# A change to a kernel

A Trainium2 kernel in raw Bass. Each change is traced through the code before it is run; then its result is given, and at the end why.

## The inputs

From the reference program:

~~~python
D_MODEL = 1024
BATCH = 1
SEQ = 256
DEPTH = 2
M_HEADS = 4
M_HEAD_DIM = 256
M_WIDTH = M_HEADS * M_HEAD_DIM
M_CHUNK = 128
CONV_WIDTH = 5
ATT_SLOTS = 8
ATT_HEAD_DIM = 64
ATT_PATTERNS = ((128, 1), (512, 4), (2048, 16))
N_PATTERNS = 3
ATT_HEADS = ATT_SLOTS * N_PATTERNS
ATT_WIDTH = ATT_HEADS * ATT_HEAD_DIM
ATT_OUT = ATT_SLOTS * ATT_HEAD_DIM
D_FF = -(-8 * D_MODEL // (3 * 256)) * 256
DN_ALPHA = (2 * DEPTH) ** 0.25
DN_BETA = (8 * DEPTH) ** -0.25
LN_EPS = 1e-5
NEG = -1e30
IN_SECTIONS = (2 * M_WIDTH, M_WIDTH, M_WIDTH, 4 * M_HEADS, 3 * ATT_WIDTH, 2 * D_MODEL)
N_IN = sum(IN_SECTIONS)
SSM_HEAD_DIM = 64
SSM_HEADS = D_MODEL // SSM_HEAD_DIM
SSM_WIDTH = SSM_HEADS * SSM_HEAD_DIM
SSM_GROUPS = 2
SSM_STATE = 128
SSM_CONV = 7
SSM_CHUNK = 128
ATTN_HEAD_DIM = 64
ATTN_HEADS = D_MODEL // ATTN_HEAD_DIM
ATTN_KV_HEADS = ATTN_HEADS // 4
ATTN_WIDTH = ATTN_HEADS * ATTN_HEAD_DIM
KV_WIDTH = ATTN_KV_HEADS * ATTN_HEAD_DIM
WINDOW = 128
ATTN_BLOCK = 128
def setup_inputs(seed=0):
    out = dict(first_inputs(seed))
    for name, value in second_inputs(seed + 1).items():
        if name != "x":
            out[name + "_2"] = value
    return out
def setup_inputs(seed=0):
    import zlib
    import numpy as np
    out = dict(_drawn_inputs(seed))
    spreads = {}
    factors = {'conv_w': 3.649,
     'conv_b': 64.0,
     'gn_w': 32.603,
     'b_ada': 3.549,
     'conv_b_2': 3.745,
     'attn_sink_2': 8.0,
     'ffn_conv_b_2': 8.0}
    for name, (base, spread) in spreads.items():
        noise = np.random.default_rng([zlib.crc32(name.encode()), seed]).standard_normal(out[name].shape)
        drawn = base * np.exp(spread * noise) if base else spread * noise
        out[name] = __import__('jax').numpy.asarray(drawn.astype(out[name].dtype))
    for name, factor in factors.items():
        out[name] = (out[name] * factor).astype(out[name].dtype)
    return out
~~~

## The kernel

This version passes the check below. Parts that the changes do not touch are left out, as marked.

~~~python
from contextlib import ExitStack
import math
import numpy as np
import concourse.bass as bass
from concourse import mybir
F32 = mybir.dt.float32
F32R = mybir.dt.float32r
ACT = mybir.ActivationFunctionType
ALU = mybir.AluOpType
AX = mybir.AxisListType.X
P = 128
T = 256
TT = T // P
D = 1024
KT = D // P
DEPTH = 2
PAIR = 2 * P
CHUNK = KT * PAIR
# ... lines 19 to 22 left out
MH, MD = 4, 256
# ... lines 24 to 30 left out
RING = 3
SPLIT = 2
HALF = CHUNK // 2
AHEAD = SPLIT
# ... lines 35 to 37 left out
BANKS = 4
WBUF = 4
LOG_EXP = "natural_log_exp_and_others"
V_ADA, V_NEXT, V_CW = 0, 6 * KT, 8 * KT
V_CB = V_CW + TAPS1 * 2 * KT
V_GN = V_CB + 2 * KT
V_LN1G, V_LN1B, V_LN2G, V_LN2B = (V_GN + KT * n for n in range(1, 5))
V_QS = V_LN2B + KT
V_END = V_QS + NPAT * SLOTS // 2
# ... lines 47 to 67 left out
def plan_first():
    ada = [("ada", i) for i in range(KT, 3 * KT)]
# ... lines 70 to 98 left out
    for i in range(FP + 1):
        if i < FP:
            plan += [("w1", i), ("w3", i)] + [("h", 4)] * (i == 0)
        if i >= 1:
            plan += [("w2", i - 1)]
        if i < 4:
            plan += [ada[3 * KT // 2 + i]]
        if 2 <= i < 2 + KT:
            plan += [("ada_next", i - 2)]
# ... lines 108 to 113 stand in the diff
         if kind != "ada_next" or l + 1 < DEPTH]
CHUNKS1 = [s for s in PLAN1 if s[0] in WEIGHTED]
MAIN1 = [s for s in CHUNKS1 if s[0] not in MODULATION]
HELD1 = [("w2", FP * l + FP - 1) for l in range(DEPTH - 1)] + [("wo", 4 * l + 3) for l in range(DEPTH)]
ROTATED1 = [s for s in PLAN1 if s[0] in ROTATING + ("ml_values", "ml_turn")]
def keep_busy(pe, out, ident, count):
    for _ in range(count):
        pe.matmul(out[:, 0:P], ident[:], ident[:], start=True, stop=True)
def turn_idle(pe, out, ident, count):
    for b in range(count):
        pe.transpose(out[:, b * P:(b + 1) * P], ident[:], ident[:])
def first_block(nc, ctx, A, hT, k):
    def sb(name, shape, dtype=F32):
        return ctx.enter_context(nc.sbuf_tensor(name, shape, dtype))
    def sem(name):
        return ctx.enter_context(nc.semaphore(name))
    ones_d, ident, eps, one = k["ones_d"], k["ident"], k["eps"], k["one"]
    vsum = k["vsum"]
    PB, MB = k["PB"], k["MB"]
    raw, w_hi, w_lo, u_hi, u_lo, weights_at = (k[n] for n in ("raw", "w_hi", "w_lo", "u_hi", "u_lo", "weights_at"))
    vecs = sb("vec", [P, DEPTH, V_END])
    wgate = sb("wgate", [P, DEPTH, KT, 16])
    wgate_hi = sb("wgate_hi", [P, KT, 16], F32R)
    wgate_lo = sb("wgate_lo", [P, KT, 16], F32R)
    bgate = sb("bgate", [16, DEPTH])
    mod1, mod = k["mod1"], sb("mod", [P, 6 * KT])
    fold = sb("fold", [P, 2, KT])
    rstd = sb("rstd", [P, T])
    lnv = sb("lnv", [P, T])
# ... lines 143 to 147 left out
    dots = sb("dots", [P, 2])
    def column(name, shape, at):
        return nc.alloc_sbuf_tensor_at(name, shape, F32, offset=k["ones1_at"] + at)
    ecol = column("ecol", [P, TT, 2, MH], 64)
    scale = column("head_scale", [P, TT, 2], 128)
# ... lines 153 to 164 left out
    ctx.enter_context(nc.sbuf_tensor("area1", [P, (106 * KB + 512 + area - nc.sbuf_base) // 4], F32))
    def place(name, shape, at, dtype=F32):
        shift = 0 if at < 60 else 128 if name.startswith("uP") else 512 if at >= 76 else 0
        return nc.alloc_sbuf_tensor_at(name, shape, dtype, offset=area + at * KB + shift)
# ... lines 169 to 182 left out
    gate = place("gate", [MH, 4, T], 76)
# ... lines 184 to 193 left out
    cen = place("cen", [P, KT, T], 76)
    S = place("S", [P, 2, 2, 2 * T], 76)
# ... lines 196 to 200 left out
    sq = place("sq", [P, KT, T], 92)
# ... lines 202 to 205 left out
    s_landed = [sem(f"weights_landed{i}") for i in range(RING)]
    s_used = sem("weights_used")
    s_hi = sem("weights_rounded")
    s_lo_dve = sem("weights_rest_by_vector")
    s_dot = sem("modulation_products_summed")
    s_gw_hi = sem("gate_weights_rounded")
    s_gw_lo = sem("gate_weights_rest")
    s_uf = sem("u_float_ready")
    s_uh = sem("u_rounded")
# ... lines 215 to 221 left out
    s_small = sem("small_landed")
    s_one = sem("ones_row_ready")
    s_ada = sem("modulation_ready")
    s_dve = sem("dve_step")
    s_act = sem("act_step")
    s_u = sem("u_ready")
    s_uP = sem("regrouped_u_ready")
    s_pre = sem("residual_ready")
# ... lines 230 to 239 left out
    s_gt = sem("gates_projected")
# ... lines 241 to 281 left out
    NB = [MB, PB]
    def local(step):
        kind, N = step
        return kind, N, *divmod(N, COUNT1[kind])
    def held(l, i):
        step = ("w2", FP * l - 1) if i == 0 else ("wo", 4 * l + 3)
# ... lines 288 to 291 left out
        return (kind, N) in HELD1 or kind == "wa" and N % 4 == 3
# ... lines 293 to 300 left out
        kind, N, l, i = local(step)
# ... lines 302 to 308 left out
    def raw_half(step, half):
        return raw[:, CHUNKS1.index(step) % RING, half * HALF:(half + 1) * HALF]
    def part(w, step, half):
        return w[:, MAIN1.index(step) % SPLIT, half * HALF:(half + 1) * HALF]
    def subtract(eng, step, half):
        eng.wait_ge(s_hi, 2 * MAIN1.index(step) + half + 1)
        eng.tensor_tensor(part(w_lo, step, half), raw_half(step, half), part(w_hi, step, half).bitcast(F32),
                          ALU.subtract).then_inc(s_lo_dve, 1)
# ... lines 317 to 322 left out
    def await_raw(sp, c):
        last = CHUNKS1[c]
        if last[0] in MODULATION:
            sp.wait_ge(s_ada, ADAS.index(last) + 1)
        else:
            sp.wait_ge(s_lo_dve, rests(last, 1))
    def load_raw(sp, c):
        sp.dma_start(raw[:, c % RING, :], A["stream1"][c]).then_inc(s_landed[c % RING], 16)
# ... lines 331 to 355 stand in the diff
                sp.wait_ge(k["s_rowc"], 1)
                sp.dma_start(k["bias_rows"], k["bias_row"][:]).then_inc(k["s_rowd"], 16)
            if c >= RING:
                await_raw(sp, c - RING)
            load_raw(sp, c)
            if c >= RING and CHUNKS1[c - RING][0] == "qk" and CHUNKS1[c - RING][1] % 8 == 5:
                l = CHUNKS1[c - RING][1] // 8
                sp.wait_ge(s_gs, l + 1)
                for g in range(4):
                    sp.dma_start(gate[:, g, :], gflat[MH * g:MH * (g + 1), :]).then_inc(s_gd, 16)
    def tensor(pe):
        def split(step, half):
            pe.wait_ge(s_lo_dve, rests(step, half))
# ... lines 369 to 374 left out
        def product(out, w, x, start=True, stop=True, **kw):
            passes = [(w[0], x[0]), (w[0], x[1]), (w[1], x[0])]
# ... lines 377 to 379 left out
        def project(step, x, parts=None):
            out = bank(step)
            for half in range(2):
                hi, lo = (w.rearrange("p (k n) -> p k n", k=KT) for w in split(step, half))
                for kt in range(KT):
                    if parts and kt in parts:
                        pe.wait_ge(*parts[kt])
# ... lines 387 to 396 stand in the diff
                pe.wait_ge(s_u, ready + kt + 1)
                for half in range(2):
                    m = product(out[:, half * T:(half + 1) * T], (hi[:, half, kt, :], lo[:, half, kt, :]),
                                (x[0][:, kt, :], x[1][:, kt, :]), kt == 0 and half == 0, kt == KT - 1,
                                skip_group_check=True)
                    if kt == KT - 1:
                        m.then_inc(s_used, 1)
        def project_tokens(step, x):
# ... lines 405 to 413 left out
            m.then_inc(s_used, 2)
# ... lines 415 to 440 left out
        def attention_values(l, n):
# ... lines 442 to 446 left out
            for b in range(4):
                g, s = ((0, b) if b < 2 else (b - 1, j))
                for odd in range(2):
                    f = (g * SLOTS + 2 * pair + odd) * AD
                    m = pe.matmul(MB[2][AD * odd:AD * odd + AD, 0:P], vA[:, s, f:f + AD],
                                  PT[:, odd, b // 2, b % 2 * P:(b % 2 + 1) * P], start=b == 0, stop=b == 3,
                                  skip_group_check=True)
                    if b == 3:
                        m.then_inc(s_av, 1)
        def sum_features(l, i, first):
            for kt in range(first, first + 2):
                pe.wait_ge(s_pre, 16 * l + 8 * i + kt + 1)
                m = pe.matmul(NB[i][0][:, 0:T], ones_d[:], hT[:, kt, :], start=kt == 0, stop=kt == KT - 1)
# ... lines 460 to 465 stand in the diff
                    m = product(MB[0][0:4 * MH, 0:T], (wgate_hi[:, kt, :], wgate_lo[:, kt, :]),
                                (u_hi[:, kt, :], u_lo[:, kt, :]), kt == 0, kt == KT - 1)
# ... lines 468 to 474 stand in the diff
                    pe.wait_ge(s_rows, 2 * l + 1)
                    for tt in range(TT):
                        for d in range(2):
                            at = (tt * 2 + d) * MH
                            m = pe.transpose(MB[3][:, at:at + MH], gsrc[:, d, tt * P:(tt + 1) * P],
                                             ident[0:MH, 0:MH])
# ... lines 481 to 581 left out
            elif kind == "w2":
                pe.wait_ge(s_hid, N + 1)
                parts = [split(step, kt) for kt in range(2)] if i == FP - 1 else ()
                for b in range(4) if i == FP - 1 else ():
                    for n in (2 * b, 2 * b + 1):
                        for kt, (hi, lo) in enumerate(parts):
                            m = product(MB[b][:, n % 2 * T:(n % 2 + 1) * T],
                                        (hi[:, n * P:(n + 1) * P], lo[:, n * P:(n + 1) * P]),
                                        (hid_hi[:, 2 * i + kt, :], hid_lo[:, 2 * i + kt, :]), False, kt == 1,
                                        skip_group_check=True)
# ... lines 592 to 597 left out
                for kt in range(2) if i < FP - 1 else ():
# ... lines 599 to 601 left out
                    for n in range(KT):
                        m = product(MB[n // 2][:, n % 2 * T:(n % 2 + 1) * T],
# ... lines 604 to 606 left out
                                    skip_group_check=True)
                    m.then_inc(s_used, 1)
    def scalar(act):
        steps = k["act_steps"]
        def link(ins):
            steps[0] += 1
            ins.then_inc(s_act, 1)
            act.wait_ge(s_act, steps[0])
        def result(step):
            act.wait_ge(s_used, done(step))
            return turn(step)
        def round_weights(n, halves=(0, 1)):
            if n >= len(MAIN1):
                return
            step = MAIN1[n]
            c = CHUNKS1.index(step)
            act.wait_ge(s_landed[c % RING], 16 * (c // RING + 1))
            for half in halves:
                if n >= SPLIT:
                    act.wait_ge(s_used, 2 * (n - SPLIT) + half + 1)
                act.activation(part(w_hi, step, half), raw_half(step, half), ACT.Copy).then_inc(s_hi, 1)
        for step in PLAN1:
            kind, N, l, i = local(step)
            if step in MAIN1 and not is_held(kind, N):
# ... lines 631 to 643 stand in the diff
                        round_weights(n, (1,))
                if N == 0:
                    act.activation(sel_m[0:32, :], ident[0:32, 0:MH], ACT.Copy).then_inc(s_sel, 1)
                    act.activation(sel_m[32:STACK, :], ident[32:STACK, 32:STACK], ACT.Copy).then_inc(s_sel, 1)
                if i == 0:
                    act.activation(one4, one[0:MH, 0:1].to_broadcast([MH, T]), ACT.Copy).then_inc(s_one, 1)
            elif kind == "gate_rows":
# ... lines 651 to 655 left out
                act.activation(lsg[:], lsg[:], ACT.Ln, bias=one[0:MH, :]).then_inc(s_lsg, 1)
            elif kind == "qk":
# ... lines 658 to 660 left out
                for half in range(2):
                    tile = 2 * i + half
                    act.activation(sth[i % 2][:, half, :], PB[b][:, half * T:(half + 1) * T], ACT.Identity,
                                   scale=conv_w(l, pad, tile), bias=vecs[:, l, V_CB + tile:V_CB + tile + 1])
                act.activation(zc[:, i % 2, :, pad:pad + T], PB[b][:].rearrange("p (a t) -> p a t", a=2),
                               ACT.Copy).then_inc(s_zc, 1)
            elif kind == "qk_silu":
                act.wait_ge(s_cacc, N + 1)
                act.activation(qkT[:, 2 * i:2 * i + 2, :], sth[i % 2][:], ACT.Silu).then_inc(s_qk, 1)
                if i == 6:
                    act.wait_ge(s_rows, 2 * l + 2)
                    act.wait_ge(s_pk0, l + 1)
                    act.activation(peaks[0:MH, :, :], rows[:, :, 0, :], ACT.Copy).then_inc(s_pkh, 1)
            elif kind == "v":
                b = result(step)
                for tt in range(TT):
                    ins = act.activation(vM[:, tt, i * T:(i + 1) * T], PB[b][:, tt * T:(tt + 1) * T], ACT.Copy,
                                         accum_out=vsum[:, tt, i, 1:2])
                ins.then_inc(s_v, 1)
            elif kind in ("aq", "ak", "av"):
# ... lines 681 to 685 left out
                else:
                    for half in range(2):
                        dst = qkA[:, 2 * n + half, :].rearrange("p (j a b) -> p j a b", j=2, b=2)
                        src = regrouped(PB[b][:, half * T:(half + 1) * T])
                        scale = vecs[:, l, V_QS + 2 * n + half:V_QS + 2 * n + half + 1] if kind == "aq" else 1.0
# ... lines 691 to 700 left out
            elif kind == "ml_centre":
                for tt in range(TT):
                    act.wait_ge(s_mcen, 2 * N + tt + 1)
                    ins = act.activation(hsq[:, tt, :], htok[:, N % 2, tt, :], ACT.Square,
                                         accum_out=spread[:, tt:tt + 1])
# ... lines 706 to 708 left out
                for tt in range(TT):
                    ins = act.activation(htok[:, N % 2, tt, :], htok[:, N % 2, tt, :], ACT.Copy,
                                         scale=inv[:, tt:tt + 1])
# ... lines 712 to 742 left out
            elif kind == "att_e":
# ... lines 744 to 746 left out
                for odd in range(2):
                    ins = act.activation(S[:, b, odd, :], S[:, b, odd, :], ACT.Exp, bias=nmx[:, b, odd:odd + 1],
                                         accum_out=den[:, b, odd:odd + 1])
# ... lines 750 to 782 left out
    def vector(dve):
# ... lines 784 to 791 left out
        def modulate(step):
            kind, N, l, i = local(step)
            n, c = ADAS.index(step) + 1, CHUNKS1.index(step)
            dve.wait_ge(s_landed[c % RING], 16 * (c // RING + 1))
            at, to = (V_ADA, mod) if kind == "ada" else (V_NEXT, mod1)
            for half in range(2):
                w = raw_half(step, half)
                dve.tensor_tensor_reduce(out=w, in0=w, in1=k["cact"][:], scale=1.0, scalar=0.0, op0=ALU.mult,
                                         op1=ALU.add, accum_out=dots[:, half:half + 1]).then_inc(s_dot, 1)
            dve.wait_ge(s_dot, 2 * n)
            dve.tensor_tensor(to[:, 2 * i:2 * i + 2], dots[:], vecs[:, l, at + 2 * i:at + 2 * i + 2],
                              ALU.add).then_inc(s_ada, 1)
            dve.wait_ge(s_ada, n)
        def rest_weights(n, halves=(0, 1)):
            if n < len(MAIN1):
                first = CHUNKS1.index(MAIN1[n - 1]) + 1 if n else 0
                for c in range(first, CHUNKS1.index(MAIN1[n])) if 1 in halves else ():
                    modulate(CHUNKS1[c])
                for half in halves:
                    subtract(dve, MAIN1[n], half)
        def halves(ap):
            return ap.rearrange("p (a t) -> p a t", a=2)
        def scale_and_shift(vec, g, b, part):
            r = rstd[:].rearrange("p (o t) -> p o t", o=1).to_broadcast([P, part.stop - part.start, T])
            link(dve.tensor_tensor(cen[:, part, :], cen[:, part, :], r, ALU.mult))
            for kt in range(part.start, part.stop):
                ins = dve.tensor_scalar(hT[:, kt, :], cen[:, kt, :], vec[:, g + kt:g + kt + 1],
                                        vec[:, b + kt:b + kt + 1], ALU.mult, ALU.add)
            link(ins)
        for step in PLAN1:
            kind, N, l, i = local(step)
            if step in MAIN1 and not is_held(kind, N):
                for n in due(MAIN1, step):
# ... lines 825 to 831 stand in the diff
                    if kt:
                        dve.wait_ge(s_uh, 8 * N + kt)
                        dve.scalar_tensor_tensor(out=u_lo[:, kt - 1, :], in0=sq[:, kt - 1, :],
# ... lines 835 to 842 stand in the diff
                        rest_weights(n, (1,))
                dve.wait_ge(s_u, 8 * N + 8)
            elif kind == "h":
                part = slice(2 * i, 2 * i + 2) if i < 4 else slice(0, KT)
                if l == 0 and i < 4:
                    r = rstd[:].rearrange("p (o t) -> p o t", o=1).to_broadcast([P, 2, T])
                    link(dve.scalar_tensor_tensor(out=hT[:, part, :], in0=cen[:, part, :], scalar=ALPHA, in1=r,
# ... lines 850 to 853 left out
            elif kind == "qk_silu" and i == 7:
                dve.wait_ge(s_gct, l + 1)
                dve.tensor_copy(gcol[:].rearrange("p a d h -> p (a d h)"), MB[3][:, 0:TT * 2 * MH]).then_inc(s_gcol, 1)
                dve.wait_ge(s_pkh, l + 1)
                dve.tensor_tensor(peaks[32:STACK, :, :], rows[:, :, 0, :], peaks[0:MH, :, :].bitcast(F32),
                                  ALU.subtract).then_inc(s_pkl, 1)
            elif kind == "gate_send":
                dve.wait_ge(s_gt, l + 1)
                dve.tensor_scalar(gflat[:], MB[0][0:4 * MH, 0:T], bgate[:, l:l + 1], None, ALU.add).then_inc(s_gs, 1)
# ... lines 863 to 1091 left out
AH, KV = 16, 4
WINDOW = 128
BUCKETS, MAX_DIST = 32, 128
# ... lines 1095 to 1146 left out
def second_block(nc, ctx, A, hT, k):
    def sb(name, shape, dtype=F32):
        at = free[0]
        free[0] = at + -(-4 * math.prod(shape[1:]) // 32) * 32
        return nc.alloc_sbuf_tensor_at(name, shape, dtype, offset=at)
# ... lines 1152 to 1154 left out
        return nc.alloc_sbuf_tensor_at(name, shape, F32, offset=at)
    def sem(name):
        return ctx.enter_context(nc.semaphore(name))
    ones_d, ones_g, ident, eps, one = k["ones_d"], k["ones_m"], k["ident"], k["eps2"], k["one"]
    free, spare = [k["base"]], [k["cact_at"]]
    PB, MB = k["PB"], k["MB"]
    raw, w_hi, w_lo, u_hi, u_lo, weights_at = (k[n] for n in ("raw", "w_hi", "w_lo", "u_hi", "u_lo", "weights_at"))
# ... lines 1162 to 1166 left out
    rstd = sb("rstd2", [P, T])
    lnv = sb("lnv2", [P, T])
# ... lines 1169 to 1182 left out
    def place(name, shape, at, dtype=F32):
        return nc.alloc_sbuf_tensor_at(name, shape, dtype, offset=area + at * KB)
# ... lines 1185 to 1201 left out
    sq = place("sq2", [P, KT, T], 0)
# ... lines 1203 to 1207 left out
    S = place("S2", [P, ABUF, 2, 2, T], 12)
# ... lines 1209 to 1215 left out
    sems = k["sems"]
    (s_hi, s_lo_dve, s_used, s_u, s_uf, s_uh, s_hid, s_hidh, s_hf, s_th, s_zc, s_cacc, s_asc, s_am, s_ae, s_an,
     s_at, s_pt, s_av, s_o, s_oh, s_var, s_rstd, s_small, s_landed, s_dve, s_act, s_one16, s_dw_hi, s_dw_lo, s_x) = (
        sems[n] for n in ("s_hi", "s_lo_dve", "s_used", "s_u", "s_uf", "s_uh", "s_hid", "s_hidh", "s_hf", "s_th",
        "s_zc", "s_cacc", "s_asc", "s_am", "s_ae", "s_an", "s_at", "s_pt", "s_av", "s_o", "s_oh", "s_var",
        "s_rstd", "s_small", "s_landed", "s_dve", "s_act", "s_one", "s_gw_hi", "s_gw_lo", "s_pre"))
# ... lines 1222 to 1240 left out
    s_col = sem("decay_columns_ready")
# ... lines 1242 to 1249 left out
    s_w = sem("ssd_weights_ready")
# ... lines 1251 to 1268 left out
        kind, N = step
# ... lines 1270 to 1284 left out
    def raw_half(step, half):
        return raw[:, slot2(CHUNKS2.index(step)), half * HALF:(half + 1) * HALF]
    def part(w, step, half):
        return w[:, MAIN2.index(step) % SPLIT, half * HALF:(half + 1) * HALF]
    def subtract(eng, step, half):
        eng.wait_ge(s_hi, ENDS["hi"] + 2 * MAIN2.index(step) + half + 1)
        eng.tensor_tensor(part(w_lo, step, half), raw_half(step, half), part(w_hi, step, half).bitcast(F32),
                          ALU.subtract).then_inc(s_lo_dve, 1)
# ... lines 1293 to 1295 left out
        kind, N, l, i = local(step)
# ... lines 1297 to 1392 left out
        def project_first(step, x, ready):
            out = bank(step)
            split(step, 1)
            slot = MAIN2.index(step) % SPLIT
            hi, lo = (w[:, slot, :].rearrange("p (h k n) -> p h k n", h=2, k=KT) for w in (w_hi, w_lo))
            for kt in range(KT):
                if kt % 2 == 0:
                    pe.wait_ge(s_u, ENDS["u"] + ready + kt + 2)
                for half in range(2):
                    m = product(out[:, half * T:(half + 1) * T], (hi[:, half, kt, :], lo[:, half, kt, :]),
                                (x[0][:, kt, :], x[1][:, kt, :]), kt == 0 and half == 0, kt == KT - 1,
                                skip_group_check=True)
                    if kt == KT - 1:
                        m.then_inc(s_used, 1)
        def accumulate(step, banks, x, tile, first, last, halves=(0, 1), tiles=range(KT)):
# ... lines 1408 to 1480 left out
        for step in PLAN2:
# ... lines 1482 to 1606 left out
        def round_weights(n, halves=(0, 1)):
            if n >= len(CHUNKS2) or CHUNKS2[n] not in MAIN2:
                return
            act.wait_ge(s_landed[slot2(n)], landed2(n))
            main = MAIN2.index(CHUNKS2[n])
            for half in halves:
                if main >= SPLIT:
                    act.wait_ge(s_used, ENDS["used"] + done(MAIN2[main - SPLIT]) - 1 + half)
                else:
                    act.wait_ge(*k["products"])
                act.activation(part(w_hi, CHUNKS2[n], half), raw_half(CHUNKS2[n], half), ACT.Copy).then_inc(s_hi, 1)
# ... lines 1618 to 1624 left out
        for step in PLAN2:
# ... lines 1626 to 1780 left out
        def rest_weights(n, halves=(0, 1)):
            if n < len(CHUNKS2) and CHUNKS2[n] in MAIN2:
                for half in halves:
                    subtract(dve, CHUNKS2[n], half)
# ... lines 1785 to 1815 left out
        for step in PLAN2:
# ... lines 1817 to 2000 left out
    k.update(last_bank=PB[ROTATED2.index(("rms", 2 * DEPTH)) % BANKS], sqn=sqn, y=uf, rstd2=rstd, lnv2=lnv, final=final, s_sq=s_sq)
    return {"sync": sync, "tensor": tensor, "scalar": scalar, "vector": vector, "gpsimd": gpsimd}
def epilogue(nc, ctx, A, hT, k):
    def sem(name):
        return ctx.enter_context(nc.semaphore(name))
    sq, y, rstd, lnv, w = k["sqn"], k["y"], k["rstd2"], k["lnv2"], k["final"]
    s_y, s_out = sem("final_ready"), sem("output_stored")
    s_x, s_var, s_rstd, s_act = (k["sems"][n] for n in ("s_pre", "s_var", "s_rstd", "s_act"))
# ... lines 2009 to 2016 left out
        for kt in range(4, KT):
# ... lines 2018 to 2021 left out
    def scalar(act):
        act.preload_act_table_set(LOG_EXP)
        for n in range(4):
            act.wait_ge(s_x, added + n + 1)
            act.activation(sq[:, 2 * n:2 * n + 2, :], hT[:, 2 * n:2 * n + 2, :], ACT.Square).then_inc(s_sq, 1)
        act.wait_ge(s_var, ENDS["var"] + norms + 1)
        act.activation(lnv[:], k["last_bank"][:, 0:T], ACT.Ln, bias=k["eps2"][:, 0:1]).then_inc(s_act, 1)
        k["act_steps"][0] += 1
        act.wait_ge(s_act, k["act_steps"][0])
        act.activation(rstd[:], lnv[:], ACT.Exp, scale=-0.5).then_inc(s_rstd, 1)
    def vector(dve):
        dve.wait_ge(s_rstd, ENDS["rstd"] + norms + 1)
        for kt in range(KT):
# ... lines 2035 to 2039 left out
def prologue(nc, ctx, A, hT, k):
    def sem(name):
        return ctx.enter_context(nc.semaphore(name))
    place, cen, sq, rstd, lnv, fold, vecs, zc = (
        k[n] for n in ("place", "cen", "sq", "rstd", "lnv", "fold", "vecs", "zc"))
    w = place("w_mod", [P, KT, CHUNK], 0)
    c = place("c", [P, D], 64)
# ... lines 2047 to 2053 stand in the diff
    s_mean, s_cen, s_sq, s_var, s_rstd = (
        sem(n) for n in ("x_mean_done", "x_centred", "x_squares_ready", "x_variance_done", "x_rstd_ready"))
# ... lines 2056 to 2110 stand in the diff
        dve.memset(k["vsum"][:], 1.0).then_inc(s_const, 1)
        dve.memset(k["one"][:], 1.0).then_inc(s_const, 1)
        dve.memset(k["eps"][:], LN_EPS).then_inc(s_const, 1)
        dve.memset(rel[BUCKETS:BUCKETS + 1, :], 1.0).then_inc(s_const, 1)
        dve.memset(k["eps2"][:], RMS_EPS).then_inc(s_const, 1)
        dve.memset(zc[:, :, :, 0:pad], 0.0).then_inc(s_const, 1)
        dve.memset(zc[:, :, :, pad + T:], 0.0).then_inc(s_const, 1)
        dve.wait_ge(s_const, 9)
# ... lines 2119 to 2149 stand in the diff
def build(nc, A):
    with ExitStack() as ctx:
        def sb(name, shape, dtype=F32):
            return ctx.enter_context(nc.sbuf_tensor(name, shape, dtype))
        k = {"ones_d": sb("ones_d", [P, P]), "ones_m": sb("ones_m", [P, P]), "ident": sb("ident", [P, P]),
             "eps": sb("eps", [P, 1]), "eps2": sb("eps2", [P, 1]), "one": sb("one", [P, 1])}
        hT = sb("hT", [P, KT, T])
        k["act_steps"], k["dve_steps"] = [0], [0]
        k["PB"] = [ctx.enter_context(nc.psum_tensor(f"projected{i}", [P, 2 * T], F32)) for i in range(BANKS)]
        k["MB"] = [ctx.enter_context(nc.psum_tensor(f"mixed{i}", [P, 2 * T], F32)) for i in range(4)]
# ... lines 2160 to 2164 left out
        k["cact"] = sb("cact", [P, D])
# ... lines 2166 to 2168 left out
        k["w_hi"] = sb("w_hi", [P, SPLIT, CHUNK], F32R)
        k["w_lo"] = sb("w_lo", [P, SPLIT, CHUNK], F32R)
        sb("gap_u", [P, (behind(k["weights_at"], nc.sbuf_base, 64) - nc.sbuf_base) // 4])
        k["u_hi"] = sb("u_hi", [P, KT, T], F32R)
        k["u_lo"] = sb("u_lo", [P, KT, T], F32R)
# ... lines 2174 to 2200 left out
def columns(w, width=PAIR):
    layers, r, cols = w.shape
    w = w.reshape(layers, r // P, P, cols // width, width // P, P).transpose(0, 3, 2, 4, 1, 5)
    return w.reshape(layers, cols // width, P, r // P * width)
def rows_of(w, tiles=2):
    layers, r, cols = w.shape
# ... lines 2207 to 2212 stand in the diff
    s, t = np.arange(P)[:, None], np.arange(T)[None, :]
    pieces = [t >= s, t[:, :P] >= s, t[:, :P] <= s, t <= s + P]
    return np.where(np.concatenate(pieces, axis=1), 0.0, NEG).astype(np.float32)
def distance_table():
    order = np.arange(T).reshape(P // 2, 2, 2).transpose(1, 0, 2).reshape(2, P)
    out = []
    for j in range(2):
        d = np.abs(order[j][:, None] - order.reshape(-1)[None, :])
# ... lines 2221 to 2224 left out
    return np.concatenate(out, axis=1).astype(np.float32)
def triangle_table():
    return (mask_table() == 0.0).astype(np.float32)
def bucket_table():
    rel = np.arange(-T + 1, T + 1)
    half, exact = BUCKETS // 2, BUCKETS // 4
# ... lines 2231 to 2238 left out
def layout(inputs):
# ... lines 2240 to 2242 left out
    part = {n: w[:, :, cut[m]:cut[m + 1]] for m, n in enumerate(("q", "k", "v", "o", "gate", "aq", "ak", "av", "gbr"))}
    ada = a["w_ada"].transpose(0, 2, 1).reshape(DEPTH, 3 * KT, 2, P, D).transpose(0, 1, 3, 2, 4)
    chunks = {"ada": ada.reshape(DEPTH, 3 * KT, P, CHUNK), "qk": columns(w[:, :, 0:2 * D]), "v": columns(part["v"]),
# ... lines 2246 to 2261 left out
    vec2 += [np.broadcast_to(a["attn_sink_2"][:, None, :], (DEPTH, P, AH))]
    out = {
        "stream2": in_order(chunks2, CHUNKS2, COUNT2),
        "vec2": np.concatenate(vec2, axis=2).transpose(1, 0, 2),
        "wdt": w2[:, :, 2560:2592].reshape(DEPTH, KT, P, 32).transpose(2, 0, 1, 3),
        "alog": a["a_log_2"].transpose(2, 0, 1),
        "bdt": a["dt_bias_2"].reshape(DEPTH, 2 * SH).T,
# ... lines 2269 to 2278 stand in the diff
        "bgate": a["b_gates"].reshape(DEPTH, 4 * MH).T,
    }
    return {n: np.ascontiguousarray(v) for n, v in out.items()}
def kernel(**inputs):
    import concourse.bacc as bacc
    from concourse.bass_utils import run_bass_kernel_spmd
    nc = bacc.Bacc("TRN2", target_bir_lowering=False, num_devices=1)
    arrays, A = {}, {}
    for name, a in layout(inputs).items():
        arrays[f"in_{name}_dram"] = a
        A[name] = nc.dram_tensor(f"in_{name}_dram", a.shape, mybir.dt.from_np(a.dtype), kind="ExternalInput").ap()
    A["out"] = nc.dram_tensor("out_dram", (P, KT, T), F32, kind="ExternalOutput").ap()
# ... lines 2291 to 2293 left out
~~~

## The check

Each version is built for the chip and then run in the instruction-level simulator with its race detector on. The run must end, and the outputs must be finite and agree with the reference within bounds. A version can fail by a data race, a semaphore race, a deadlock, NaN or inf, wrong values, a read of memory that it has not written, or a refusal by the build. The simulator fills memory that was never written with NaN and refuses most reads of bytes that still belong to an earlier tile.

## Change 1, to the kernel above

~~~diff
--- before.py
+++ after.py
@@ -108,6 +108,7 @@
     return plan + [("ln", 1)]
 PROMPT = ("o", "gbr", "xbc", "ak2", "av2", "aq2", "z", "wo2")
 MODULATION = ("ada", "ada_next")
+OPENING = (("qk", 0), ("gate", 0), ("v", 0))
 WEIGHTED = MODULATION + ("qk", "v", "aq", "ak", "av", "o", "gbr", "wa", "wb", "wo", "w1", "w3", "w2")
 ROTATING = tuple(k for k in WEIGHTED if k not in MODULATION + ("wb", "w2"))
 PLAN1 = [(kind, COUNT1[kind] * l + i) for l in range(DEPTH) for kind, i in plan_first()
@@ -331,25 +332,23 @@
     def load_gates(sp):
         sp.dma_start(wgate[:], A["wgate"]).then_inc(s_small, 16)
         sp.dma_start(bgate[:], A["bgate"]).then_inc(s_small, 16)
-    def round_first(act):
-        act.wait_ge(s_landed[0], 16)
-        for half in range(2):
-            act.activation(part(w_hi, MAIN1[0], half), raw_half(MAIN1[0], half), ACT.Copy).then_inc(s_hi, 1)
-    def rest_first(dve):
-        for half in range(2):
-            subtract(dve, MAIN1[0], half)
+    def round_first(act, c, half):
+        act.wait_ge(s_landed[c], 16)
+        act.activation(part(w_hi, MAIN1[c], half), raw_half(MAIN1[c], half), ACT.Copy).then_inc(s_hi, 1)
+    def rest_first(dve, c, half):
+        subtract(dve, MAIN1[c], half)
     k["sems"] = {"s_hi": s_hi, "s_lo_dve": s_lo_dve, "s_used": s_used, "s_u": s_u, "s_uf": s_uf, "s_uh": s_uh,
                  "s_hid": s_hid, "s_hidh": s_hidh, "s_hf": s_hf, "s_th": s_th, "s_zc": s_zc, "s_cacc": s_cacc,
                  "s_asc": s_asc, "s_am": s_am, "s_ae": s_ae, "s_an": s_an, "s_at": s_at, "s_pt":
                  s_pt, "s_av": s_av, "s_o": s_o, "s_oh": s_oh, "s_var": s_var, "s_rstd": s_rstd, "s_small": s_small,
                  "s_landed": s_landed, "s_dve": s_dve, "s_act": s_act, "s_one": s_one, "s_gw_hi": s_gw_hi,
-                 "s_gw_lo": s_gw_lo, "s_pre": s_pre}
+                 "s_gw_lo": s_gw_lo, "s_pre": s_pre, "s_gt": s_gt}
     k.update(place=place, cen=cen, sq=sq, rstd=rstd, lnv=lnv, fold=fold, vecs=vecs, zc=zc, await_raw=await_raw,
              load_raw=load_raw, load_gates=load_gates, round_first=round_first, rest_first=rest_first,
              modulations=(s_ada, len(ADAS)), products=(s_used, 2 * len(MAIN1)), last_var=(s_var, 2 * DEPTH),
              wgates=(wgate, wgate_hi, wgate_lo), s_scaled=s_scaled, rstd1=rstd, turned=(s_hm, MH * DEPTH))
     def sync(sp):
-        for c in range(1, len(CHUNKS1)):
+        for c in range(2, len(CHUNKS1)):
             if c == RING:
                 sp.dma_start(mask[:], A["mask"]).then_inc(s_tab, 16)
                 sp.dma_start(dist[:], A["dist"]).then_inc(s_tab, 16)
@@ -387,10 +386,9 @@
                     m = product(out[:, half * T:(half + 1) * T], (hi[:, kt, :], lo[:, kt, :]),
                                 (x[0][:, kt, :], x[1][:, kt, :]), kt == 0, kt == KT - 1)
                 m.then_inc(s_used, 1)
-        def project_first(step, x, ready, idle=0):
+        def project_first(step, x, ready):
             out = bank(step)
             split(step, 1)
-            keep_busy(pe, out, ident, idle)
             slot = MAIN1.index(step) % SPLIT
             hi, lo = (w[:, slot, :].rearrange("p (h k n) -> p h k n", h=2, k=KT) for w in (w_hi, w_lo))
             for kt in range(KT):
@@ -460,6 +458,8 @@
             return m
         for step in PLAN1:
             kind, N, l, i = local(step)
+            if step in OPENING:
+                continue
             if kind == "gate":
                 pe.wait_ge(s_gw_lo, l + 1)
                 for kt in range(KT):
@@ -468,7 +468,7 @@
                 m.then_inc(s_gt, 1)
             elif kind == "qk":
                 if i == 0:
-                    project_first(step, (u_hi, u_lo), 16 * l, 0 if l else 9)
+                    project_first(step, (u_hi, u_lo), 16 * l)
                 else:
                     project(step, (u_hi, u_lo))
                 if i == 7:
@@ -631,13 +631,11 @@
                 for n in due(MAIN1, step):
                     round_weights(n)
             if kind == "u":
-                for kt in range(KT):
+                for kt in range(KT) if N else ():
                     act.wait_ge(s_uf, 8 * N + kt + 1)
                     act.activation(u_hi[:, kt, :], sq[:, kt, :], ACT.Identity, bias=fold[:, 1, kt:kt + 1])\
                        .then_inc(s_uh, 1)
                 if N == 0:
-                    for n in range(1, AHEAD):
-                        round_weights(n)
                     act.wait_ge(s_small, 32)
                 else:
                     for n in held(l, i):
@@ -825,7 +823,7 @@
                     rest_weights(n)
             vec = vecs[:, l]
             if kind == "u":
-                for kt in range(KT + 1):
+                for kt in range(KT + 1) if N else ():
                     if kt < KT:
                         dve.scalar_tensor_tensor(out=sq[:, kt, :], in0=cen[:, kt, :], scalar=fold[:, 0, kt:kt + 1],
                                                  in1=rstd[:], op0=ALU.mult, op1=ALU.mult).then_inc(s_uf, 1)
@@ -835,8 +833,6 @@
                                                  scalar=fold[:, 1, kt - 1:kt], in1=u_hi[:, kt - 1, :].bitcast(F32),
                                                  op0=ALU.add, op1=ALU.subtract).then_inc(s_u, 1)
                 if N == 0:
-                    for n in range(1, AHEAD):
-                        rest_weights(n)
                     dve.wait_ge(s_small, 32)
                 else:
                     for n in held(l, i):
@@ -2047,7 +2043,8 @@
     onehot = place("onehot", [BUCKETS + 1, 2 * T], 68)
     bias_row = place("bias_row", [AH, 2 * T], 70)
     rel = place("rel", [BUCKETS + 1, AH], 72)
-    dots = place("x_dots", [P, 2 * KT], 73)
+    plus = place("x_scale_bias", [P, KT], 73)
+    ccol = place("c_column", [P, KT, 2], 74)
     x = place("x", [P, KT, T], 84)
     s_x, s_in, s_const, s_c = (
         sem(n) for n in ("x_landed", "small_inputs_landed", "constants_ready", "condition_ready"))
@@ -2056,55 +2053,134 @@
     s_dve, s_act = k["sems"]["s_dve"], k["sems"]["s_act"]
     s_w = [sem(f"x_weights_landed{i}") for i in range(KT)]
     s_row, s_rowc, s_rowd = sem("bias_row_projected"), sem("bias_row_copied"), sem("bias_row_stored")
-    psum = k["PB"]
+    s_vec, s_col, s_shp, s_shift, s_scale = (sem(n) for n in (
+        "vectors_landed", "condition_column_ready", "x_shift_projected", "x_shift_ready", "x_scale_ready"))
+    s_hi, s_lo_dve, s_used, s_u, s_uf, s_uh, s_gt, s_gw_hi, s_gw_lo = (k["sems"][n] for n in (
+        "s_hi", "s_lo_dve", "s_used", "s_u", "s_uf", "s_uh", "s_gt", "s_gw_hi", "s_gw_lo"))
+    w_hi, w_lo, u_hi, u_lo = (k[n] for n in ("w_hi", "w_lo", "u_hi", "u_lo"))
+    PB, MB = k["PB"], k["MB"]
+    shifts = [MB[1], PB[2], MB[2], MB[3]]
     wgate, wgate_hi, wgate_lo = k["wgates"]
     k.update(s_rowc=s_rowc, s_rowd=s_rowd, bias_row=bias_row)
     def sync(sp):
         sp.dma_start(x[:], A["xT"]).then_inc(s_x, 16)
         sp.dma_start(c[:], A["c"].to_broadcast([P, D])).then_inc(s_c, 16)
-        sp.dma_start(vecs[:], A["vec1"]).then_inc(s_in, 16)
-        sp.dma_start(k["ident"][:], A["ident"]).then_inc(s_in, 16)
-        sp.dma_start(onehot[:], A["onehot"]).then_inc(s_in, 16)
-        sp.dma_start(rel[0:BUCKETS, :], A["rel"]).then_inc(s_in, 16)
+        sp.dma_start(ccol[:], A["ccol"]).then_inc(s_col, 16)
+        sp.dma_start(vecs[:], A["vec1"]).then_inc(s_vec, 16)
         k["load_gates"](sp)
+        k["load_raw"](sp, 0)
         for i in range(KT):
-            if i == KT // 2:
-                k["load_raw"](sp, 0)
             sp.dma_start(w[:, i, :], A["first_ada"][i]).then_inc(s_w[i], 16)
+            if i == 1:
+                k["load_raw"](sp, 1)
+            if i == 2:
+                sp.dma_start(k["ident"][:], A["ident"]).then_inc(s_in, 16)
+                sp.dma_start(onehot[:], A["onehot"]).then_inc(s_in, 16)
+                sp.dma_start(rel[0:BUCKETS, :], A["rel"]).then_inc(s_in, 16)
     def tensor(pe):
+        def triple(out, a, b, start, stop, **kw):
+            passes = [(a[0], b[0]), (a[0], b[1]), (a[1], b[0])]
+            for n, (one, other) in enumerate(passes):
+                m = pe.matmul(out, one, other, start=start and n == 0, stop=stop and n == 2, **kw)
+            return m
+        def shift(i):
+            pe.wait_ge(s_w[i], 16)
+            if i >= len(shifts):
+                pe.wait_ge(s_shift, i - len(shifts) + 1)
+            for kt in range(KT):
+                m = pe.matmul(shifts[i % len(shifts)][:, 0:2], w[:, i, kt * P:(kt + 1) * P], ccol[:, kt, :],
+                              start=kt == 0, stop=kt == KT - 1)
+            m.then_inc(s_shp, 1)
+        def values(kt):
+            for tt in range(TT):
+                t = slice(tt * P, (tt + 1) * P)
+                m = triple(PB[1][:, tt * T:(tt + 1) * T], (u_hi[:, kt, t], u_lo[:, kt, t]),
+                           (v_hi[:, kt], v_lo[:, kt]), kt == 0 and tt == 0, kt == KT - 1, skip_group_check=True)
+            return m
+        q_hi, q_lo = (a[:, 0, :].rearrange("p (h k n) -> p h k n", h=2, k=KT) for a in (w_hi, w_lo))
+        v_hi, v_lo = (a[:, 1, :].rearrange("p (h k n) -> p k h n", h=2, k=KT) for a in (w_hi, w_lo))
         pe.wait_ge(s_const, 6)
-        keep_busy(pe, psum[3], k["ones_d"], 13)
+        keep_busy(pe, PB[2], k["ones_d"], 13)
         pe.wait_ge(s_x, 16)
         for kt in range(KT):
-            m = pe.matmul(psum[0][:, 0:T], k["ones_d"][:], x[:, kt, :], start=kt == 0, stop=kt == KT - 1)
+            m = pe.matmul(MB[2][:, 0:T], k["ones_d"][:], x[:, kt, :], start=kt == 0, stop=kt == KT - 1)
         m.then_inc(s_mean, 1)
-        keep_busy(pe, psum[3], k["ones_d"], 8)
+        keep_busy(pe, PB[2], k["ones_d"], 8)
         for kt in range(KT):
             if kt % 4 == 0:
                 pe.wait_ge(s_sq, kt // 4 + 1)
-            m = pe.matmul(psum[1][:, 0:T], k["ones_d"][:], sq[:, kt, :], start=kt == 0, stop=kt == KT - 1)
+            m = pe.matmul(MB[3][:, 0:T], k["ones_d"][:], sq[:, kt, :], start=kt == 0, stop=kt == KT - 1)
         m.then_inc(s_var, 1)
-        pe.wait_ge(s_in, 64)
-        pe.matmul(psum[2][0:AH, :], rel[:], onehot[:], start=True, stop=True).then_inc(s_row, 1)
+        pe.wait_ge(s_col, 17)
+        shift(0)
+        for kt in range(KT):
+            if kt + 1 < KT:
+                shift(kt + 1)
+            if kt == 0:
+                pe.wait_ge(s_lo_dve, 2)
+                pe.wait_ge(s_gw_lo, 1)
+            if kt == 2:
+                pe.wait_ge(s_lo_dve, 4)
+            pe.wait_ge(s_u, kt + 1)
+            for half in range(2):
+                m = triple(PB[0][:, half * T:(half + 1) * T], (q_hi[:, half, kt, :], q_lo[:, half, kt, :]),
+                           (u_hi[:, kt, :], u_lo[:, kt, :]), kt == 0 and half == 0, kt == KT - 1, skip_group_check=True)
+                if kt == KT - 1:
+                    m.then_inc(s_used, 1)
+            m = triple(MB[0][0:4 * MH, 0:T], (wgate_hi[:, kt, :], wgate_lo[:, kt, :]), (u_hi[:, kt, :], u_lo[:, kt, :]),
+                       kt == 0, kt == KT - 1)
+            if kt == KT - 1:
+                m.then_inc(s_gt, 1)
+            if kt >= 2:
+                values(kt - 2)
+            if kt == 4:
+                pe.wait_ge(s_in, 48)
+                pe.matmul(PB[3][0:AH, :], rel[:], onehot[:], start=True, stop=True).then_inc(s_row, 1)
+        values(KT - 2)
+        pe.wait_ge(s_rowc, 1)
+        values(KT - 1).then_inc(s_used, 2)
     def scalar(act):
         act.wait_ge(s_c, 16)
         act.activation(k["cact"][:], c[:], ACT.Silu).then_inc(s_c, 1)
+        act.wait_ge(s_col, 16)
+        act.activation(ccol[:], ccol[:], ACT.Silu).then_inc(s_col, 1)
         act.preload_act_table_set(LOG_EXP)
         for n in range(2):
             act.wait_ge(s_cen, n + 1)
             act.activation(sq[:, 4 * n:4 * n + 4, :], cen[:, 4 * n:4 * n + 4, :], ACT.Square).then_inc(s_sq, 1)
+        act.wait_ge(k["sems"]["s_small"], 32)
+        act.activation(wgate_hi[:], wgate[:, 0], ACT.Copy).then_inc(s_gw_hi, 1)
+        for half in range(2):
+            k["round_first"](act, 0, half)
         act.wait_ge(s_var, 1)
         act.wait_ge(s_const, 6)
-        act.activation(lnv[:], psum[1][:, 0:T], ACT.Ln, bias=k["eps"][:, 0:1]).then_inc(s_act, 1)
+        act.activation(lnv[:], MB[3][:, 0:T], ACT.Ln, bias=k["eps"][:, 0:1]).then_inc(s_act, 1)
         k["act_steps"][0] += 1
         act.wait_ge(s_act, k["act_steps"][0])
         act.activation(rstd[:], lnv[:], ACT.Exp, scale=-0.5).then_inc(s_rstd, 1)
-        act.wait_ge(k["sems"]["s_small"], 32)
-        act.activation(wgate_hi[:], wgate[:, 0], ACT.Copy).then_inc(k["sems"]["s_gw_hi"], 1)
-        k["round_first"](act)
-        act.wait_ge(s_row, 1)
-        act.activation(bias_row[:], psum[2][0:AH, :], ACT.Copy).then_inc(s_rowc, 1)
+        act.wait_ge(s_vec, 16)
+        for kt in range(KT):
+            act.wait_ge(s_shp, kt + 1)
+            act.activation(fold[:, 1, kt:kt + 1], shifts[kt % len(shifts)][:, 0:1], ACT.Identity,
+                           bias=vecs[:, 0, V_ADA + kt:V_ADA + kt + 1]).then_inc(s_shift, 1)
+            act.wait_ge(s_shift, kt + 1)
+            act.wait_ge(s_uf, kt + 1)
+            act.activation(u_hi[:, kt, :], sq[:, kt, :], ACT.Identity, bias=fold[:, 1, kt:kt + 1]).then_inc(s_uh, 1)
+            if kt < 2:
+                k["round_first"](act, 1, kt)
+            if kt == 5:
+                act.wait_ge(s_row, 1)
+                act.activation(bias_row[:], PB[3][0:AH, :], ACT.Copy).then_inc(s_rowc, 1)
     def vector(dve):
+        def scale(i):
+            dve.wait_ge(s_w[i], 16)
+            part = w[:, i, HALF:2 * HALF]
+            dve.tensor_tensor_reduce(out=part, in0=part, in1=k["cact"][:], scale=1.0, scalar=plus[:, i:i + 1],
+                                     op0=ALU.mult, op1=ALU.add, accum_out=fold[:, 0, i:i + 1]).then_inc(s_scale, 1)
+        def rest_of_u(kt):
+            dve.wait_ge(s_uh, kt + 1)
+            dve.scalar_tensor_tensor(out=u_lo[:, kt, :], in0=sq[:, kt, :], scalar=fold[:, 1, kt:kt + 1],
+                                     in1=u_hi[:, kt, :].bitcast(F32), op0=ALU.add, op1=ALU.subtract).then_inc(s_u, 1)
         pad = TAPS1 // 2
         dve.memset(k["ones_d"][:], 1.0 / D).then_inc(s_const, 1)
         dve.memset(k["ones_m"][:], 1.0 / MD).then_inc(s_const, 1)
@@ -2119,31 +2195,32 @@
         dve.wait_ge(s_mean, 1)
         for n in range(2):
             part = slice(4 * n, 4 * n + 4)
-            mean = psum[0][:, 0:T].rearrange("p (o t) -> p o t", o=1).to_broadcast([P, 4, T])
+            mean = MB[2][:, 0:T].rearrange("p (o t) -> p o t", o=1).to_broadcast([P, 4, T])
             dve.tensor_tensor(cen[:, part, :], x[:, part, :], mean, ALU.subtract).then_inc(s_cen, 1)
         dve.wait_ge(s_cen, 2)
+        dve.wait_ge(s_vec, 16)
+        dve.tensor_scalar(plus[:], vecs[:, 0, V_ADA + KT:V_ADA + 2 * KT], 1.0, None, ALU.add).then_inc(s_dve, 1)
+        dve.wait_ge(s_dve, 1)
+        k["dve_steps"][0] = 1
         dve.wait_ge(s_c, 17)
-        for i in range(KT):
-            if i == KT // 2:
-                dve.wait_ge(k["sems"]["s_gw_hi"], 1)
-                dve.tensor_tensor(wgate_lo[:], wgate[:, 0], wgate_hi[:].bitcast(F32), ALU.subtract)\
-                   .then_inc(k["sems"]["s_gw_lo"], 1)
-            dve.wait_ge(s_w[i], 16)
-            for half in range(2):
-                part = w[:, i, half * HALF:(half + 1) * HALF]
-                dve.tensor_tensor_reduce(out=part, in0=part, in1=k["cact"][:], scale=1.0, scalar=0.0, op0=ALU.mult,
-                                         op1=ALU.add, accum_out=dots[:, 2 * i + half:2 * i + half + 1])\
-                   .then_inc(s_dve, 1)
-            if i == KT - 2:
-                k["rest_first"](dve)
-        dve.wait_ge(s_dve, 2 * KT)
-        dve.wait_ge(s_in, 64)
-        dve.tensor_tensor(fold[:, 1, :], dots[:, 0:KT], vecs[:, 0, V_ADA:V_ADA + KT], ALU.add).then_inc(s_dve, 1)
-        dve.scalar_tensor_tensor(out=fold[:, 0, :], in0=dots[:, KT:2 * KT], scalar=1.0,
-                                 in1=vecs[:, 0, V_ADA + KT:V_ADA + 2 * KT], op0=ALU.add, op1=ALU.add).then_inc(s_dve, 1)
-        dve.wait_ge(s_dve, 2 * KT + 2)
-        k["dve_steps"][0] = 2 * KT + 2
+        scale(0)
+        dve.wait_ge(s_gw_hi, 1)
+        dve.tensor_tensor(wgate_lo[:], wgate[:, 0], wgate_hi[:].bitcast(F32), ALU.subtract).then_inc(s_gw_lo, 1)
+        for half in range(2):
+            k["rest_first"](dve, 0, half)
         dve.wait_ge(s_rstd, 1)
+        for kt in range(KT):
+            if kt:
+                scale(kt)
+            dve.wait_ge(s_scale, kt + 1)
+            dve.scalar_tensor_tensor(out=sq[:, kt, :], in0=cen[:, kt, :], scalar=fold[:, 0, kt:kt + 1], in1=rstd[:],
+                                     op0=ALU.mult, op1=ALU.mult).then_inc(s_uf, 1)
+            if kt in (1, 2):
+                k["rest_first"](dve, 1, kt - 1)
+            if 1 <= kt < KT - 1:
+                rest_of_u(kt - 1)
+            if kt >= KT - 2:
+                rest_of_u(kt)
     def gpsimd(pool):
         pass
     return {"sync": sync, "tensor": tensor, "scalar": scalar, "vector": vector, "gpsimd": gpsimd}
@@ -2207,6 +2284,8 @@
     return w.reshape(layers, r // P // tiles, tiles, P, cols).transpose(0, 1, 3, 2, 4).reshape(layers, -1, P, tiles * cols)
 def tiled(v):
     return v.reshape(v.shape[0], -1, P).transpose(0, 2, 1)
+def tiled_rows(w):
+    return w.T.reshape(-1, P, w.shape[0])
 def in_order(chunks, order, count):
     return np.ascontiguousarray(np.stack([chunks[kind][N // count[kind], N % count[kind]] for kind, N in order]))
 def mask_table():
@@ -2269,10 +2348,10 @@
         "onehot": bucket_table(), "tri": triangle_table(), "rel": a["rel_bias_2"],
         "final": tiled(a["final_norm_w_2"][None])[0],
         "xT": a["x"][0].T.reshape(KT, P, T).transpose(1, 0, 2),
-        "c": a["c"],
+        "c": a["c"], "ccol": np.repeat(a["c"].reshape(KT, P).T[:, :, None], 2, axis=2),
         "ident": np.eye(P, dtype=np.float32),
         "mask": mask_table(), "dist": distance_table(),
-        "first_ada": chunks["ada"][0, :KT],
+        "first_ada": np.concatenate([columns(a["w_ada"][:1, :, 0:D], P)[0], tiled_rows(a["w_ada"][0, :, D:2 * D])], axis=2),
         "stream1": in_order(chunks, CHUNKS1, COUNT1),
         "vec1": np.concatenate([tiled(v) for v in vec], axis=2).transpose(1, 0, 2),
         "wgate": part["gate"].reshape(DEPTH, KT, P, 16).transpose(2, 0, 1, 3),
~~~

### Trace

1. The diff in order.
 - `OPENING` names qk 0, gate 0 and v 0. `round_first`/`rest_first` take a chunk and a half. `s_gt` is exported.
 - `sync` starts at chunk 2. The PE skips `OPENING`, and scalar and vector skip `u` for N = 0.
 - The prologue gets `plus` (73 KB), `ccol` (74 KB) and five semaphores, with shift banks MB[1], PB[2], MB[2], MB[3].
 - Shift becomes a PE product and scale stays on DVE. The first qk, gate and v products are interleaved there.
 - The host gives `ccol`, `tiled_rows` and a new `first_ada`.

2. Host layout. `columns(w_ada[:1,:,0:D], P)[0]` reshapes to (1,8,128,8,1,128) and transposes to (l, column tile, p, 1, kt, n), so row p holds kt*128+n. `w[:, i, kt*P:(kt+1)*P]` is then K by M for column tile i. `tiled_rows` gives [i, p, :] = column D+128i+p over all D inputs, what a reduction against `cact` needs. Together 2048 = CHUNK. `ccol[p, kt, :]` is c[128kt+p] twice, matching. The values agree with the old dots: shift from the first D columns, scale from the second with 1 added through `plus`.

3. Space. w takes 0 to 64 KB, c 64 to 68, onehot 68 to 70, bias_row 70 to 72, rel 64 bytes at 72, plus 32 bytes at 73, ccol 64 bytes at 74, cen from 76 KB+512. Nothing overlaps.

4. Loads and small inputs. The PE waits `s_col` 17 (DMA 16 plus Silu 1), and scalar waits 16 first. `vecs` moved to `s_vec`; vector and scalar both wait 16 before reading it. Does anything lose the old `s_in` 64? `s_in` now counts ident, onehot and rel, and the PE waits 48, all three. Scalar's later read of ident follows `act.wait_ge(s_row, 1)`, and vector follows `s_uh` 8, which scalar gives after that. The rel memset is the sixth `s_const`, which the PE waited for. No reader is exposed.

5. Scale on DVE. For i = 0, `s_w[0]` is awaited, then the upper half of w[:,0] is rewritten while the PE reads only the lower half. `accum_out=fold[:, 0, i:i+1]` is read after `s_scale` kt+1. `plus` is awaited with `s_dve` 1, and `dve_steps` becomes 1, which agrees with one increment. `scalar=plus[...]` is a [P,1] operand at partition 0; a per-partition scalar is a legal kind of VectorE operand per the Trainium skill's VectorE page, though the builder's signature here is not printed.

6. Run for kt = 0 and 1.
 - PE: shift(0), shift(1), then waits `s_lo_dve` 2, `s_gw_lo` 1, `s_u` 1.
 - DVE: scale(0), wgate_lo after `s_gw_hi`, two rests after `s_hi` 1 and 2, `s_rstd`, then uf(0).
 - ACT: shp 1, fold, `s_uf` 1, u_hi(0), round(1,0), giving `s_hi` 3.
 - DVE kt=1: scale(1), uf(1), rest(1,0) on `s_hi` 3, rest_of_u(0) on `s_uh` 1, giving `s_u` 1.
 - ACT kt=1 needs shp 2 (already issued) and `s_uf` 2, then gives `s_hi` 4.
 No cycle.

7. Middle and last. PE kt=2 waits `s_lo_dve` 4; DVE kt=2 supplies it after `s_hi` 4 from ACT kt=1. At PE kt=4, shift(5) waits `s_shift` 2, then `s_u` 5, which DVE gives at kt=5 after `s_uh` 5. The bias row follows, and ACT kt=5 waits `s_row` after u_hi(5). shift(6) comes at PE kt=5, needing `s_u` 5 behind it and `s_shift` 3. DVE kt=6 runs rest_of_u(5) then (6), kt=7 runs (7): eight in order. ACT kt=7 needs shp 8, from PE kt=6 after `s_u` 6, available. The loop finishes.

8. Is a PSUM bank touched by two engines? The mean in MB[2] is read by DVE before `s_u` 1, and shift(2) is issued after that wait. MB[3] is read by Ln; shift(3) follows `s_u` 2. Reuse at i = 4..7 waits `s_shift` 1..4, the read of the same bank. PB[3] is read into bias_row, and the PE waits `s_rowc` before `values(KT - 1)`. PB[2]'s last scalar read (kt=5) precedes `s_uh` 8, hence `s_u` 8, so later projections are ordered.

9. Accumulation. PB[0] has start only at kt=0, half=0; the other half finds cleared bits and overwrites, as the Trainium skill's PSUM page states for `first_mm`. PB[1] does likewise with tt=0. values runs 0..5 at kt=2..7, then 6 and 7. MB[0] starts at kt=0. Shift groups use other banks, so no clear lands on an open group.

10. Counts. qk 0 gives `s_used` 1+1, v gives 2, the same 2 per chunk as `project_tokens`. `s_u`, `s_uh`, `s_uf` reach 8, so N = 1 keeps its 8*N base; `s_hi` and `s_lo_dve` reach 4. `round_weights` for n = 2 waits `s_used` 1, supplied here. Chunk 1 loads once, in the prologue, since `sync` begins at 2. That v 0 is MAIN1[1], CHUNKS1[1] and second in the rotation depends on plan lines left out; nothing printed contradicts it.

11. Does a first-block write hit w or ccol while the PE still reads them? Scalar passed shp 8 and vector passed `s_uh` 8, both after shift(7). Scalar also passed `s_uf` 8, after scale(7). sq is still read by rest_of_u(7) when scalar moves on, but its next projection result waits `s_used`, which needs `s_u` 8. That closes it for the printed writers.

12. Operands. `values` feeds a [P,2,128] moving view into [P,256] out: 256 columns, at most 512, one bank. Lines of `project_tokens` on the same layout are left out. The fp32 shift product has K = M = 128, N = 2, legal. Slots 0 and 1 of w_hi/w_lo are written before the `s_lo_dve` 2 and 4 waits.

13. Weighing. No printed line yields a fault. The riskiest new access is the PE overwriting a shift bank that scalar reads, closed by `pe.wait_ge(s_shift, i - len(shifts) + 1)`. Residual doubt lies in the pointer scalar of the reduction and the unseen plan order. A pass is expected.

Verdict before the run: it passes the check (chance of passing: 80 in 100).

### Result

The version passed the check. It also gave the right result on a Trainium2 chip.

## Why change 1 passed

A near version failed with a data race:

~~~text
PsumBankConflict: PSUM bank conflict (core 0): Activation READ(mixed1) and the earlier PE WRITE(mixed1) both use PSUM bank 5, partitions 0-31, and nothing orders them: the earlier instruction is PE instruction #53 and engine Activation is only synchronized with PE instructions through #45.
Prior Instruction I-911 :  PE Matmult out=[dt.float32@mixed1_set+2:[[512, 128], [1, 2]]] in=[dt.float32@c_column_98_set+14:[[16, 128], [1, 2]], dt.float32@w_mod_92_set+2944:[[16384, 128], [1, 128]]] start_tensor_calc=False stop_tensor_calc=True tile_size=(128, 128) tile_position=(0, 0)  update:S[x_shift_projected]++1
[cut]
~~~

From that version to this one:

~~~diff
--- before.py
+++ after.py
@@ -2060,4 +2060,5 @@
     w_hi, w_lo, u_hi, u_lo = (k[n] for n in ("w_hi", "w_lo", "u_hi", "u_lo"))
     PB, MB = k["PB"], k["MB"]
+    shifts = [MB[1], PB[2], MB[2], MB[3]]
     wgate, wgate_hi, wgate_lo = k["wgates"]
     k.update(s_rowc=s_rowc, s_rowd=s_rowd, bias_row=bias_row)
@@ -2085,6 +2086,8 @@
         def shift(i):
             pe.wait_ge(s_w[i], 16)
+            if i >= len(shifts):
+                pe.wait_ge(s_shift, i - len(shifts) + 1)
             for kt in range(KT):
-                m = pe.matmul(MB[1][:, 2 * i:2 * i + 2], w[:, i, kt * P:(kt + 1) * P], ccol[:, kt, :],
+                m = pe.matmul(shifts[i % len(shifts)][:, 0:2], w[:, i, kt * P:(kt + 1) * P], ccol[:, kt, :],
                               start=kt == 0, stop=kt == KT - 1)
             m.then_inc(s_shp, 1)
@@ -2159,5 +2162,5 @@
         for kt in range(KT):
             act.wait_ge(s_shp, kt + 1)
-            act.activation(fold[:, 1, kt:kt + 1], MB[1][:, 2 * kt:2 * kt + 1], ACT.Identity,
+            act.activation(fold[:, 1, kt:kt + 1], shifts[kt % len(shifts)][:, 0:1], ACT.Identity,
                            bias=vecs[:, 0, V_ADA + kt:V_ADA + kt + 1]).then_inc(s_shift, 1)
             act.wait_ge(s_shift, kt + 1)
~~~

The change could most easily break where the PE writes the x-shift columns into PSUM while the Activation engine reads earlier ones. In the near version all eight shifts went to MB[1], at columns `2 * i:2 * i + 2`. The message ties to that: the prior matmul writes `mixed1_set+2`, two elements in, from `w_mod` offset 2944 = 2048 + 7·128, so it is the last product of shift(1). It increments `x_shift_projected`. Each shift is eight matmuls, so #45, eight before #53, is the last product of shift(0), and the reader is the kt = 0 activation reading columns 0:1: it waits only `s_shp` 1, and the PE issues shift(1) straight after shift(0). The columns are disjoint, but the bank and partitions 0-31 are the same.

The rule, from the message and the PSUM page: a bank and quadrant must be ordered between two engines, whatever the addresses.

Here `shifts = [MB[1], PB[2], MB[2], MB[3]]` puts shift(1) in PB[2] while scalar reads MB[1]. On reuse, `pe.wait_ge(s_shift, i - len(shifts) + 1)` makes shift(4) wait `s_shift` 1, the read of shift(0), and shift(7) wait 4. The mean read of MB[2] and the Ln read of MB[3] precede `s_u` 1, which the PE waits for before shift(2). This version passed the check and was right on the chip.

The trace in hindsight. Step 8 decided it: bank by bank, with the reuse waits 1 to 4 recounted correctly. Step 7 cites shift(6) "needing `s_u` 5 behind it and `s_shift` 3", which recounts correctly: it is issued at kt = 5 after the `s_u` 5 wait of kt = 4. Steps 10 and 12 rested on left-out lines: the plan order placing v 0 second, and the layout in `project_tokens`. The result settles both, and also the doubt over `scalar=plus[:, i:i + 1]` as a pointer scalar in the reduction.

To carry over. When a small PE product is interleaved with another engine's reads of earlier results, check that each PSUM bank and quadrant has an ordering wait both ways; disjoint columns of one bank do not suffice, and rotated banks need a wait on the reader before reuse.
